# Redistribution of the precomputed gate-projection products and other filler work across the four attention head pairs

A Trainium2 kernel in Tile, reviewed for correctness before it was run.

## The reference

~~~python
import jax, jax.numpy as jnp
from jax import lax
import numpy as np
D_MODEL = 1024
BATCH = 1
SEQ = 1024
DEPTH = 1
N_META = 16
CHUNK = 128
META_PAD = CHUNK - N_META
RET_HEADS = 4
RET_DK = 128
RET_DV = 256
ATT_HEADS = 8
ATT_GROUPS = 2
ATT_HD = 128
WINDOW = 128
ROPE_THETA = 10000.0
EPS = 1e-6
NEG_INF = -1e30
RET_QK = RET_HEADS * RET_DK
RET_V = RET_HEADS * RET_DV
ATT_Q = ATT_HEADS * ATT_HD
ATT_KV = ATT_GROUPS * ATT_HD
IN_SPLIT = (RET_QK, RET_QK, RET_V, RET_V, ATT_Q, ATT_KV, ATT_KV, ATT_Q, D_MODEL, D_MODEL)
D_IN = 2 * RET_QK + 2 * RET_V + 2 * ATT_Q + 2 * ATT_KV + 2 * D_MODEL
kernel_name = "hybrid_retention_swa_encoder_block"
def _rms_norm(x, w):
    xf = x.astype(jnp.float32)
    y = xf * lax.rsqrt(jnp.mean(xf * xf, axis=-1, keepdims=True) + EPS)
    return (y * w.astype(jnp.float32)).astype(x.dtype)
def _split_in(z):
    parts = []
    start = 0
    for size in IN_SPLIT:
        parts.append(z[..., start:start + size])
        start += size
    return parts
def _rotary(t, pos):
    d = t.shape[-1]
    half = d // 2
    inv = ROPE_THETA ** (-jnp.arange(half, dtype=jnp.float32) * 2.0 / d)
    ang = pos[:, None] * inv[None, :]
    cos = jnp.cos(ang)[None, :, None, :]
    sin = jnp.sin(ang)[None, :, None, :]
    tf = t.astype(jnp.float32)
    t1, t2 = tf[..., :half], tf[..., half:]
    return jnp.concatenate([t1 * cos - t2 * sin, t2 * cos + t1 * sin], axis=-1)
def _pad_front(t):
    return jnp.pad(t, ((0, 0), (META_PAD, 0)) + ((0, 0),) * (t.ndim - 2))
def _retention_direction(q, k, v, log_gamma, strict):
    B, L, H, DK = q.shape
    DV = v.shape[-1]
    nc = L // CHUNK
    q = q.reshape(B, nc, CHUNK, H, DK)
    k = k.reshape(B, nc, CHUNK, H, DK)
    v = v.reshape(B, nc, CHUNK, H, DV)
    idx = jnp.arange(CHUNK, dtype=jnp.float32)
    rel = idx[:, None] - idx[None, :]
    vis = (rel > 0) if strict else (rel >= 0)
    decay = jnp.where(vis[None], jnp.exp(jnp.where(vis, rel, 0.0)[None] * log_gamma[:, None, None]), 0.0)
    s = jnp.einsum("bnihd,bnjhd->bnhij", q, k) * decay[None, None]
    inner = jnp.einsum("bnhij,bnjhv->bnihv", s, v)
    k_decay = jnp.exp((CHUNK - 1 - idx)[:, None] * log_gamma[None, :])
    kv = jnp.einsum("bnjhd,bnjhv->bnhdv", k * k_decay[None, None, :, :, None], v)
    chunk_decay = jnp.exp(CHUNK * log_gamma)[None, :, None, None]
    def step(state, kv_c):
        return chunk_decay * state + kv_c, state
    _, s_prev = lax.scan(step, jnp.zeros((B, H, DK, DV), jnp.float32), jnp.moveaxis(kv, 1, 0))
    s_prev = jnp.moveaxis(s_prev, 0, 1)
    q_decay = jnp.exp((idx + 1.0)[:, None] * log_gamma[None, :])
    cross = jnp.einsum("bnihd,bnhdv->bnihv", q * q_decay[None, None, :, :, None], s_prev)
    return (inner + cross).reshape(B, L, H, DV)
def _bidirectional_retention(q, k, v, log_gamma_f, log_gamma_b):
    fwd = _retention_direction(q, k, v, log_gamma_f, False)
    flip = lambda t: jnp.flip(t, axis=1)
    bwd = flip(_retention_direction(flip(q), flip(k), flip(v), log_gamma_b, True))
    return fwd + bwd
def _windowed_sink_attention(q, k, v, sink):
    B, Lp, H, hd = q.shape
    G = k.shape[2]
    R = H // G
    nb = Lp // CHUNK
    qb = q.reshape(B, nb, CHUNK, G, R, hd)
    def band(t):
        tp = jnp.pad(t, ((0, 0), (CHUNK, CHUNK), (0, 0), (0, 0))).reshape(B, nb + 2, CHUNK, G, hd)
        return jnp.concatenate([tp[:, :-2], tp[:, 1:-1], tp[:, 2:]], axis=2)
    kb, vb = band(k), band(v)
    km, vm = k[:, META_PAD:CHUNK], v[:, META_PAD:CHUNK]
    qpos = jnp.arange(Lp).reshape(nb, CHUNK)
    kpos = (jnp.arange(nb)[:, None] - 1) * CHUNK + jnp.arange(3 * CHUNK)[None, :]
    kp = kpos[:, None, :]
    ok = (jnp.abs(qpos[:, :, None] - kp) <= WINDOW) & (kp >= CHUNK) & (kp < Lp)
    scale = ATT_HD ** -0.5
    s_band = jnp.einsum("bnqgrd,bnkgd->bngrqk", qb, kb) * scale
    s_band = jnp.where(ok[None, :, None, None], s_band, NEG_INF)
    s_meta = jnp.einsum("bnqgrd,bmgd->bngrqm", qb, km) * scale
    s = jnp.concatenate([s_band, s_meta], axis=-1)
    sink_l = sink.astype(jnp.float32).reshape(G, R)[None, None, :, :, None, None]
    m = jnp.maximum(jnp.max(s, axis=-1, keepdims=True), sink_l)
    p = jnp.exp(s - m)
    p = p / (jnp.sum(p, axis=-1, keepdims=True) + jnp.exp(sink_l - m))
    o = (jnp.einsum("bngrqk,bnkgd->bnqgrd", p[..., :3 * CHUNK], vb)
         + jnp.einsum("bngrqm,bmgd->bnqgrd", p[..., 3 * CHUNK:], vm))
    return o.reshape(B, Lp, H, hd)
def _hybrid_layer(h, pre_w, w_in, dec_f, dec_b, ret_nw, w_rb, sink, w_ab, w_o, post_w):
    B, T, _ = h.shape
    u = _rms_norm(h, pre_w)
    z = u @ w_in
    rq, rk, rv, rg, aq, ak, av, ag, gr, ga = _split_in(z)
    pos = jnp.arange(T, dtype=jnp.float32)
    rq = _pad_front(_rotary(rq.reshape(B, T, RET_HEADS, RET_DK), pos))
    rk = _pad_front(_rotary(rk.reshape(B, T, RET_HEADS, RET_DK), pos) * (RET_DK ** -0.5))
    rv = _pad_front(rv.reshape(B, T, RET_HEADS, RET_DV).astype(jnp.float32))
    lg_f = jax.nn.log_sigmoid(dec_f.astype(jnp.float32))
    lg_b = jax.nn.log_sigmoid(dec_b.astype(jnp.float32))
    o_r = _bidirectional_retention(rq, rk, rv, lg_f, lg_b)[:, META_PAD:]
    mu = jnp.mean(o_r, axis=-1, keepdims=True)
    var = jnp.mean(jnp.square(o_r - mu), axis=-1, keepdims=True)
    o_r = ((o_r - mu) * lax.rsqrt(var + EPS)).reshape(B, T, RET_V)
    o_r = o_r * ret_nw.astype(jnp.float32) * jax.nn.silu(rg.astype(jnp.float32))
    y_r = o_r.astype(h.dtype) @ w_rb
    aq = _pad_front(_rotary(aq.reshape(B, T, ATT_HEADS, ATT_HD), pos))
    ak = _pad_front(_rotary(ak.reshape(B, T, ATT_GROUPS, ATT_HD), pos))
    av = _pad_front(av.reshape(B, T, ATT_GROUPS, ATT_HD).astype(jnp.float32))
    o_a = _windowed_sink_attention(aq, ak, av, sink)[:, META_PAD:].reshape(B, T, ATT_Q)
    o_a = o_a * jax.nn.silu(ag.astype(jnp.float32))
    y_a = o_a.astype(h.dtype) @ w_ab
    mix = jax.nn.sigmoid(gr) * y_r + jax.nn.sigmoid(ga) * y_a
    out = mix @ w_o
    return h + _rms_norm(out, post_w)
def setup_inputs(seed: int = 0) -> dict:
    key = jax.random.key(seed)
    ks = jax.random.split(key, 12)
    f32 = jnp.float32
    nrm = jax.random.normal
    base_decay = jnp.log(2.0 ** (5.0 + jnp.arange(RET_HEADS, dtype=f32)) - 1.0)
    return {
        "x": nrm(ks[0], (BATCH, SEQ, D_MODEL), f32),
        "meta_tokens": nrm(ks[1], (N_META, D_MODEL), f32),
        "pre_norm_w": 1.0 + 0.02 * nrm(ks[2], (DEPTH, D_MODEL), f32),
        "w_in": nrm(ks[3], (DEPTH, D_MODEL, D_IN), f32) * D_MODEL ** -0.5,
        "ret_decay_fwd": base_decay[None] + 0.1 * nrm(ks[4], (DEPTH, RET_HEADS), f32),
        "ret_decay_bwd": base_decay[None] + 0.1 * nrm(ks[5], (DEPTH, RET_HEADS), f32),
        "ret_norm_w": 1.0 + 0.02 * nrm(ks[6], (DEPTH, RET_V), f32),
        "w_ret_branch": nrm(ks[7], (DEPTH, RET_V, D_MODEL), f32) * RET_V ** -0.5,
        "attn_sink": 0.5 * nrm(ks[8], (DEPTH, ATT_HEADS), f32),
        "w_attn_branch": nrm(ks[9], (DEPTH, ATT_Q, D_MODEL), f32) * ATT_Q ** -0.5,
        "w_out": nrm(ks[10], (DEPTH, D_MODEL, D_MODEL), f32) * D_MODEL ** -0.5,
        "post_norm_w": 1.0 + 0.02 * nrm(ks[11], (DEPTH, D_MODEL), f32),
    }
def reference(x, meta_tokens, pre_norm_w, w_in, ret_decay_fwd, ret_decay_bwd, ret_norm_w,
              w_ret_branch, attn_sink, w_attn_branch, w_out, post_norm_w):
    B = x.shape[0]
    meta = jnp.broadcast_to(meta_tokens.astype(x.dtype)[None], (B, N_META, x.shape[-1]))
    h = jnp.concatenate([meta, x], axis=1)
    for layer in range(DEPTH):
        h = _hybrid_layer(h, pre_norm_w[layer], w_in[layer], ret_decay_fwd[layer], ret_decay_bwd[layer],
                          ret_norm_w[layer], w_ret_branch[layer], attn_sink[layer], w_attn_branch[layer],
                          w_out[layer], post_norm_w[layer])
    return h[:, N_META:]
_drawn_inputs = setup_inputs
def setup_inputs(seed=0):
    import zlib
    import numpy as np
    out = dict(_drawn_inputs(seed))
    spreads = {}
    factors = {}
    for name, (base, spread) in spreads.items():
        noise = np.random.default_rng([zlib.crc32(name.encode()), seed]).standard_normal(out[name].shape)
        drawn = base * np.exp(spread * noise) if base else spread * noise
        out[name] = __import__('jax').numpy.asarray(drawn.astype(out[name].dtype))
    for name, factor in factors.items():
        out[name] = (out[name] * factor).astype(out[name].dtype)
    return out
~~~

## The kernel before

This version passed the check below.

Parts that the change does not touch are left out, as marked.

~~~python
from contextlib import ExitStack
import concourse.bass as bass
import concourse.tile as tile
from concourse import mybir
from concourse._compat import with_exitstack
F32 = mybir.dt.float32
R = mybir.dt.float32r
AF = mybir.ActivationFunctionType
ALU = mybir.AluOpType
D = 1024
SEQ = 1024
NM = 16
T = NM + SEQ
P = 128
KT = D // P
NB = SEQ // P
NH = 4
EPS = 1e-6
SCALE = 128 ** -0.5
PIECES = [(0, 272), (272, 528), (528, 784), (784, 1040)]
HALVES = [(16, 528), (528, 1040)]
MW = 416
FILL = {**{h: (8, 8, 0, 8, 8, 8, 8, 0) for h in range(3)}, 3: (16, 10, 10, 10, 9, 9, 8, 0)}
PRE = {u: (2, 3) if u > 5 else (2,) for u in range(2, 14)}
U_QK, U_V, U_G = 0, 4, 8
U_AK, U_AV, U_AQ, U_AG = 12, 13, 14, 18
U_GR, U_GA = 22, 26
def cols(c):
    return (0, NM) if c == 0 else (NM + P * (c - 1), NM + P * c)
@with_exitstack
def block_kernel(ctx: ExitStack, tc: tile.TileContext, xT, x, w_in, w_rb, w_ab, w_out, vecs, dec, sink,
                 post_w, rope, tab, out):
    nc = tc.nc
    PSUM = bass.MemoryType.PSUM
    keep = ctx.enter_context(tc.tile_pool(name="keep", bufs=1))
    w_stack = ExitStack()
    wp = w_stack.enter_context(tc.tile_pool(name="wp", bufs=1, side="right"))
    ps = ctx.enter_context(tc.tile_pool(name="ps", bufs=1, reuse_waits="tile", space=PSUM))
    dram = ctx.enter_context(tc.tile_pool(name="dram", bufs=1, space=bass.MemoryType.DRAM))
    banks = {"pj": 3, "p1": 2, "p2": 2, "p3": 1}
    def bank(tag, name):
        return ps.tile([P, 512], F32, tag=tag, bufs=banks[tag], name=name)
    pj, p1, p2, p3 = ((lambda name, tag=tag: bank(tag, name)) for tag in banks)
    oTr_d = dram.tile([KT, P, SEQ], F32, tag="oTr", name="oTr_d")
    oTa_d = dram.tile([KT, P, SEQ], F32, tag="oTa", name="oTa_d")
    mx_d = dram.tile([KT, P, SEQ], F32, tag="mx", name="mx_d")
    tg_d = dram.tile([2 * KT, P, SEQ], F32, tag="tg", name="tg_d")
    e_d = {(u, p): dram.tile([P, 512], F32, tag=f"e{u}{p}", name=f"e{u}_{p}") for u in PRE for p in PRE[u]}
    xs_d = {n: dram.tile([4, P, 512], F32, tag=f"xs{n}", name=f"xs{n}") for n in ("T1", "T2", "T3", "T4")}
    pre_d = {n: [dram.tile([P, 4, 512], F32, tag=f"pre{n}{s}", name=f"pre{n}{s}") for s in range(2)]
             for n in ("T1", "T2", "T3", "T4")}
    def mm3(o, ah, al, bh, bl, first, last, free_group=False):
        kw = {"skip_group_check": True} if free_group else {}
        nc.tensor.matmul(o, ah, bh, start=first, stop=False, **kw)
        nc.tensor.matmul(o, al, bh, start=False, stop=False, **kw)
        return nc.tensor.matmul(o, ah, bl, start=False, stop=last, **kw).ins
    def pool_hi(o, i):
        return nc.gpsimd.tensor_scalar(o, i, 1.0, 1.0, op0=ALU.mult, op1=ALU.mult).ins
    def dve_lo(o, i, hi):
        return nc.vector.tensor_tensor(o, i, hi.bitcast(F32), ALU.subtract).ins
    vec = keep.tile([P, 2 * KT], F32, name="vec")
    sinkc = keep.tile([P, 8], F32, name="sinkc")
    nsink = keep.tile([P, 8], F32, name="nsink")
    dtab = keep.tile([P, 28], F32, name="dtab")
    rcol = keep.tile([P, 9], F32, name="rcol")
    rbc = keep.tile([P, T], F32, name="rbc")
    rnw = keep.tile([P, KT], F32, name="rnw")
    mhalf = keep.tile([P, 16], F32, name="mhalf")
    nc.vector.memset(mhalf, -0.5)
    def load_w(src, u, act=False):
        hi, lo = [], []
        for s in range(2):
            raw = keep.tile([P, 4, 256], F32, tag="wr", bufs=2, name=f"wr{u}_{s}")
            nc.sync.dma_start(raw, src[u, :, 4 * s:4 * s + 4, :])
            h = wp.tile([P, 4, 256], R, tag="wh", bufs=4, name=f"wh{u}_{s}")
            l = wp.tile([P, 4, 256], R, tag="wl", bufs=4, name=f"wl{u}_{s}")
            if act:
                nc.scalar.copy(h, raw)
            else:
                pool_hi(h, raw)
            dve_lo(l, raw, h)
            hi.append(h)
            lo.append(l)
        return (lambda k, a, b: hi[k // 4][:, k % 4, a:b]), (lambda k, a, b: lo[k // 4][:, k % 4, a:b])
    big = [[keep.tile([P, 4, T], R, name=f"big{i}_{s}") for i in range(2)] for s in range(2)]
# ... lines 86 to 96 left out
    xm = wp.tile([P, KT, 2 * 32], R, name="xm")
# ... lines 98 to 102 left out
    def projT(w, c, name, meta=None, between=None):
# ... lines 104 to 115 left out
        for k in range(KT):
            done = mm3(t[0:b - a, 0:256], xh[k][:, a:b], xl[k][:, a:b], wh(k, 0, 256), wl(k, 0, 256), k == 0,
                       k == KT - 1, between is not None)
            if between:
                with tc.issue_after(done):
                    between(k)
        return t
    ra_stack = ExitStack()
    ra = ra_stack.enter_context(tc.tile_pool(name="ra", bufs=1, reuse_waits="tile"))
    ident = ra.tile([P, P], F32, name="ident")
    cr = ra.tile([P, T], F32, name="cr")
    sr = ra.tile([P, T], F32, name="sr")
    def rope_evac(t, a, b, o, nm):
        n = b - a
        m1 = ra.tile([P, 512], F32, tag="m1", bufs=2, name=f"m1_{nm}")
        m2 = ra.tile([P, 512], F32, tag="m2", bufs=2, name=f"m2_{nm}")
# ... lines 132 to 136 left out
    DT = ra.tile([P, NH, P], F32, name="DT")
    tabt = ra.tile([P, 3 * P + 5], F32, name="tabt")
    idx = tabt[:, 3 * P:3 * P + 5]
    mask = ra.tile([P, MW], F32, name="mask")
    warm = ra.tile([P, 1], F32, name="warm")
    ones, onef = (ra.tile([P, 2], t, name=n) for n, t in (("ones", R), ("onef", F32)))
    dect, neg, na, e, e2, s_, ss, acc, lg = (ra.tile([P, 8], F32, name=n) for n in (
        "dect", "neg", "na", "e", "e2", "s_", "ss", "acc", "lg"))
    ecst, ex = (ra.tile([P, 28], F32, name=n) for n in ("ecst", "ex"))
    ms, r2 = (ra.tile([P, 9], F32, name=n) for n in ("ms", "r2"))
    qd = ra.tile([P, 2 * NH, NB], F32, name="qd")
    kdr = ra.tile([P, 2 * NH, 9], F32, name="kdr")
# ... lines 149 to 177 left out
    def decay_table(hs):
        for h in hs:
            t = ra.tile([P, P], F32, tag="rw", bufs=3, name=f"dd{h}")
# ... lines 181 to 184 left out
    def evac_qk0(*pieces):
        if 0 not in qk:
            qk[0] = [], ra.tile([P, 4, 272], F32, tag="kp", bufs=2, name="kr0")
        q, kt = qk[0]
        for i in pieces:
# ... lines 190 to 192 left out
            else:
                o = ra.tile([P, 512], F32, tag="q", bufs=6, name=f"qr0_{i}")
                q.append(o)
            rot = rope_evac(t, a, b, o, f"qk0_{i}")
        return rot
    with tc.tile_pool(name="setup", bufs=1, reuse_waits="tile") as st:
        xr = [st.tile([P, T], F32, tag="xr", bufs=KT, name=f"xr{k}") for k in range(KT)]
        wt = [], []
        raws = []
        for i in range(2):
            raws.append(keep.tile([P, 4, 256], F32, tag="wr", bufs=2, name=f"wr0_{i}"))
            for j, lst in enumerate(wt):
                lst.append(wp.tile([P, 4, 256], R, tag="wl" if j else "wh", bufs=4, name=f"w0_{i}_{j}"))
# ... lines 206 to 214 left out
        nc.scalar.dma_start(xr[0][:, 0:528], xT[0, :, 0:528])
        with tc.issue_after(nc.scalar.activation(warm, warm, AF.Exp).ins):
            nc.scalar.dma_start(dect, dec.partition_broadcast(P))
            nc.scalar.dma_start(idx, tab[:, MW + 3 * P:])
# ... lines 219 to 249 left out
        for k in range(KT):
            t = xr[k]
            parts = [(0, 528), (528, T)] if k == 0 else [(0, T)]
            for a, b in parts:
                nc.scalar.activation(xh[k][:, a:b], t[:, a:b], AF.Copy, scale=vec[:, k:k + 1])
                with tc.issue_after(sums[k - 2] if k > 3 else exponents) if k > 2 else ExitStack():
                    low = nc.vector.scalar_tensor_tensor(xl[k][:, a:b], t[:, a:b], vec[:, k:k + 1],
                                                         xh[k][:, a:b].bitcast(F32), op0=ALU.mult, op1=ALU.subtract)
            if k == 2:
                with tc.issue_after(low.ins):
                    decays()
                    decay_series()
                    exponents = decay_exponents()
                decay_columns()
            if k == 0:
                with tc.issue_after(low.ins), tc.issue_after(raised[1]):
                    exponentials()
                    nc.gpsimd.tensor_tensor(e, ecst[:, 0:8], na, ALU.pow)
            if k == 1:
                third()
            if k == 3:
                with tc.issue_after(exponents):
                    fifth()
            qk0_mm(k)
            squares.append(st.tile([P, T], F32, tag="sq", bufs=4, name=f"sq{k}"))
            nc.scalar.activation(squares[k], t, AF.Square)
            if k > 1:
                with tc.issue_after(exponents if k == 2 else low.ins):
                    add_square(k - 1)
        with tc.issue_after(low.ins):
            pack_meta()
            wv0 = load_w(w_in, U_V, act=True)
        add_square(KT - 1)
        with tc.issue_after(sums[KT - 1]):
            rotated = evac_qk0(0)
        sq = squares[-1]
        sqh, sql = (st.tile([P, T], R, name=n) for n in ("sqh", "sql"))
        nc.scalar.copy(sqh, sq)
        with tc.issue_after(rotated):
            split = dve_lo(sql, sq, sqh)
        pms = p1("pms")
        def sums_by_rows(k):
            for c in (k, 8)[:1 + k // 7]:
                a, b = cols(c)
                for i, t in enumerate((sqh, sql)):
                    nc.tensor.matmul(pms[0:b - a, 2 * c:2 * c + 2], t[:, a:b], ones, start=i == 0, stop=i == 1)
        with tc.issue_after(split):
            rotated = evac_qk0(1)
        vmeta0 = ra.tile([P, 272], F32, tag="ak", bufs=2, name="vmeta0")[0:NM, 0:256]
        first = [projT(wv0, 0, "pv0_0", vmeta0), projT(wv0, 1, "pv0_1"), projT(wv0, 2, "pv0_2", None, sums_by_rows)]
    with tc.issue_after(rotated):
        turned = evac_qk0(4)
    with tc.issue_after(turned):
        nc.vector.tensor_scalar(ms[0:NM, 0:1], pms[0:NM, 0:1], 1.0 / D, EPS, op0=ALU.mult, op1=ALU.add)
        nc.vector.tensor_scalar(ms[:, 1:9], pms[:, 2:18].rearrange("p (c e) -> p c e", e=2)[:, :, 0], 1.0 / D, EPS,
# ... lines 305 to 316 left out
    def row_factors(cs):
        t = p1(f"rb{cs[0]}")
        base = cols(cs[0])[0]
        for c in cs:
            a, b = cols(c)
            n = b - a
            rw = ra.tile([P, P], F32, tag="rw", bufs=3, name=f"rw{c}")
# ... lines 324 to 337 left out
    def cdb(h):
        return dtab[:, 24 + h:25 + h]
    va_stack = ExitStack()
    va = va_stack.enter_context(tc.tile_pool(name="va", bufs=1, reuse_waits="tile"))
    vraw = va.tile([P, NB, 256], F32, name="vraw")
    vm = va.tile([P, 256], R, name="vm")
    vmt = va.tile([NM, 256], F32, name="vmt")
    r_stack = ExitStack()
    rp = r_stack.enter_context(tc.tile_pool(name="rp", bufs=1, reuse_waits="tile"))
    def gen_qk(h):
        w = load_w(w_in, U_QK + h)
        q, kt = [], ra.tile([P, 4, 272], F32, tag="kp", bufs=2, name=f"kr{h}")
# ... lines 350 to 354 left out
        for i, (a, b) in enumerate(HALVES):
            t = yield from proj(w, 0, a, b, f"pq{h}_{i}")
            o = ra.tile([P, 512], F32, tag="q", bufs=6, name=f"qr{h}_{i}")
            rope_evac(t, a, b, o, f"q{h}_{i}")
            q.append(o)
            yield
    pend = []
    def retention(h, fill):
        q, kt = qk[h]
        qh, ql = [], []
        for i in range(2):
            a = rp.tile([P, 512], R, tag="qh", bufs=2, name=f"qh{h}_{i}")
            b = rp.tile([P, 512], R, tag="ql", bufs=2, name=f"ql{h}_{i}")
            qh.append(a)
            ql.append(b)
        wv = wv0 if h == 0 else load_w(w_in, U_V + h)
        kvb = [None] + [rp.tile([P, 256], F32, tag="kvb", bufs=NB - 1, name=f"kvb{h}_{c}") for c in range(1, NB)]
        op = [rp.tile([P, 256], F32, tag="op", bufs=NB, name=f"op{h}_{c}") for c in range(NB)]
        vmeta = rp.tile([NM, 256], F32, tag="vmeta", bufs=2, name=f"vmeta{h}")
# ... lines 374 to 384 left out
        def stage1(c):
            n = NM if c == 0 else P
            pv = first.pop(0) if first else projT(wv, c, f"pv{h}_{c}", vmeta)
            vh = rp.tile([P, 256], R, tag="vh", bufs=4, name=f"vh{h}_{c}")
            vl = rp.tile([P, 256], R, tag="vl", bufs=4, name=f"vl{h}_{c}")
# ... lines 390 to 396 left out
            for d in ("f", "b"):
                if d == "f" and c > 7 or d == "b" and c < 2:
                    continue
                sc = kd_(h, c, n) if d == "f" else kd_(NH + h, c, n)
                a = rp.tile([P, P], R, tag="kh" + d, bufs=2, name=f"kh{d}{h}_{c}")
                b = rp.tile([P, P], R, tag="kl" + d, bufs=2, name=f"kl{d}{h}_{c}")
# ... lines 403 to 407 left out
            if c > 0:
                sd = rp.tile([P, P], F32, tag="sd", bufs=3, name=f"sd{h}_{c}")
                a = rp.tile([P, P], R, tag="sh", bufs=3, name=f"sh{h}_{c}")
                b = rp.tile([P, P], R, tag="sl", bufs=3, name=f"sl{h}_{c}")
# ... lines 412 to 416 left out
        def split_state(sr_, nm):
            a = rp.tile([P, 256], R, tag="Sh", bufs=2, name=f"Sh{nm}")
            b = rp.tile([P, 256], R, tag="Sl", bufs=2, name=f"Sl{nm}")
# ... lines 420 to 422 left out
        def stage2(c):
# ... lines 424 to 434 left out
            if "f" in kd:
                a, b = kd["f"]
                mm3(pk[:, 0:256], a[0:n], b[0:n], vh[0:n], vl[0:n], True, True)
                new = rp.tile([P, 256], F32, tag="S", bufs=2, name=f"Sf{h}_{c}")
# ... lines 439 to 452 left out
        for c in range(9):
            if c < 8:
                stage1(c + 1)
            if c == 1:
                while pend:
                    pend.pop(0)()
            if h == 0 and c == 4:
                pins.extend((state["v"], state["vl"], state["S"]))
            if h == NH - 1 and 1 < c < 6:
                with tc.issue_after(state["vl"]):
                    turn_factors(*PIECES[c - 2])
            if h < NH - 1 and c == 4:
                with tc.issue_after(state["vl"]):
                    decay_table((h + 1,))
            if h == 1 and c in (2, 4, 6):
                with tc.issue_after(state["v"]):
                    row_factors({2: (0, 1, 2), 4: (3, 4, 5), 6: (6, 7, 8)}[c])
            stage2(c)
        ost = [None]
        def finish(c):
# ... lines 473 to 476 left out
            if c % 2 == 0:
                ost[0] = rp.tile([P, 2, 256], F32, tag="ost", bufs=2, name=f"ost{h}_{c}")
# ... lines 479 to 485 left out
        for c in range(NB, 0, -1):
            o = op[c - 1]
            if c > 1:
                nxt = kvb[c - 1]
                if c < NB:
                    nxt = rp.tile([P, 256], F32, tag="S", bufs=2, name=f"Sb{h}_{c}")
# ... lines 492 to 499 left out
            bs = rp.tile([P, 6], F32, tag="bs", bufs=2, name=f"bs{h}_{c}")
            mv = rp.tile([P, 2], F32, tag="mv", bufs=2, name=f"mv{h}_{c}")
            rs = rp.tile([P, 1], F32, tag="rs", bufs=2, name=f"rs{h}_{c}")
# ... lines 503 to 508 left out
            if c < NB:
                with tc.issue_after(near):
                    state["n", c + 1]()
            if c < 8:
                with ExitStack() as behind:
                    for p in pins:
                        behind.enter_context(tc.issue_after(p))
                    fill(KT)
            if c < NB - 1:
# ... lines 518 to 533 left out
    def split_q(hp, e_, i):
        o = aq[hp][e_, i]
        h, l = (aw.tile([P, 512], R, tag=f"aq{t}", bufs=4, name=f"aq{t}{hp}_{i}{e_}") for t in "hl")
# ... lines 537 to 539 left out
    def gen_aq(hp, i):
# ... lines 541 to 544 left out
        for e_ in range(2):
            t = yield from proj(wq[hp], P * e_, a, b, f"paq{hp}_{i}{e_}")
            o = ra.tile([P, 512], F32, tag="q", bufs=6, name=f"aq{hp}_{i}{e_}")
# ... lines 548 to 552 left out
    def gen_ak(g):
        if not wak:
            wak.append(load_w(w_in, U_AK))
        kh, kl = (ra.tile([P, 4, 272], R, tag="kp", bufs=2, name=f"kT{s}{g}") for s in "hl")
        kT[g] = (kh, kl)
        for i, (a, b) in enumerate(PIECES):
            t = yield from proj(wak[0], P * g, a, b, f"pak{g}_{i}")
            o = ra.tile([P, 272], F32, tag="ak", bufs=2, name=f"akr{g}_{i}")
# ... lines 561 to 569 left out
    SUMS = ("T1", (0, 0), (0, 1), (0, 0)), ("T3", (0, 1), (1, 1), (0, 1)), ("T2", (1, 1), (1, 1), (0, 0)), (
        "T4", (1, 0), (1, 0), (1, 1))
    def sum_row(k):
        x = {}
        for i in range(2):
            t = keep.tile([P, 4, 256], F32, tag="wr", bufs=2, name=f"xs{i}{k}").rearrange("p a b -> p (a b)")
# ... lines 576 to 587 left out
    def pre_split(k, behind):
        x = w.pop(k)
        for n, o, a, b in SUMS:
            with tc.issue_after(behind):
                nc.vector.tensor_tensor(x[o], x[a], x[b], ALU.subtract)
            h, l = (stage(f"w{n}{k}{e_}", s, R) for s, e_ in enumerate("hl"))
# ... lines 594 to 599 left out
    def gen_pre(u):
        g = nc.vector.tensor_tensor
        n = P * len(PRE[u])
        raw = [keep.tile([P, 4, 256], F32, tag="wr", bufs=2, name=f"we{u}_{j}") for j in range(len(PRE[u]))]
        for j, t in enumerate(reversed(raw)):
# ... lines 605 to 611 left out
        h = wp.tile([P, 4, 256], R, tag="wh", bufs=4, name=f"weh{u}")[:, :, 0:n]
        l = wp.tile([P, 4, 256], R, tag="wl", bufs=4, name=f"wel{u}")[:, :, 0:n]
        nc.scalar.copy(h, t[:, :, 0:n])
        dve_lo(l, t[:, :, 0:n], h)
        for p in PRE[u]:
# ... lines 617 to 623 left out
            o = ra.tile([P, 512], F32, tag=f"m{p - 1}", bufs=2, name=f"e{u}_{p}")
            nc.scalar.copy(o, b)
            nc.sync.dma_start(e_d[u, p], o)
            yield
    def pieces(gen, n):
        for _ in range(n):
            yield next(gen)
    def all_pre():
        for u in PRE:
            yield from gen_pre(u)
    pre = all_pre()
    with tc.issue_after(normed):
        evac_qk0(2)
        decay_table((0,))
        evac_qk0(3, 5)
    for h in range(NH):
        fill, drain = filler([gen_qk(h + 1), pieces(pre, (4, 4, 8)[h])] if h < 3 else [gen_ak(0), pieces(pre, 8), gen_aq(0, 0)])
        if h == 0:
            with tc.issue_after(normed):
                nc.vector.tensor_tensor(qd, rcol[:, 1:9].unsqueeze(1).to_broadcast([P, 2 * NH, NB]),
                                        dtab[:, 8:16].unsqueeze(2).to_broadcast([P, 2 * NH, NB]), ALU.mult)
        with tc.issue_after(rotated):
            retention(h, fill)
            drain()
# ... lines 648 to 651 left out
    B = {"B11": [big[s][0][:, :, half[0]] for s in range(2)], "T1": [big[s][0][:, :, half[1]] for s in range(2)],
         "B21": [big[s][1][:, :, half[0]] for s in range(2)], "B22": [big[s][1][:, :, half[1]] for s in range(2)]}
    PROD = {1: ("A11", "B11"), 2: ("A12", "B21"), 3: ("S4", "B22"), 4: ("A22", "T4"), 5: ("S1", "T1"),
            6: ("S2", "T2"), 7: ("S3", "T3")}
    free = ["pj"] * 3
    POST = {2: (0, 0), 7: (1, 1), 3: (0, 1), 4: (1, 0)}
    last = "o", 3, 4
    sub, mul, add = ALU.subtract, ALU.mult, ALU.add
    def stage(name, j=0, dt=F32):
        return (yp if j else lp).tile([P, 512], dt, tag=f"sg{int(j)}", bufs=8 if j else 7, name=name)
    def gtile(name):
        return gp.tile([P, 512], F32, tag="g", bufs=6, name=name)
# ... lines 664 to 667 left out
    class Phase:
        def __init__(self, nm, seq, load, post, fetch=None, apart=(), early=(), pre={}):
            self.nm, self.load, self.post, self.fetch, self.pre = nm, load, post, fetch, pre
            self.seq = [(u, p) for u, p in seq if p not in pre.get(u, ())]
            self.apart, self.early = apart, early
            self.raw, self.s, self.ops, self.u, self.e = {}, {}, {}, {}, {}
# ... lines 674 to 679 left out
        def raw_tile(self, u, j):
            t = (lp if u % 2 else keep).tile([P, 4, 256], F32, tag="wr", bufs=2, name=f"wr{self.nm}{u}_{j}")
            self.raw[u, j] = t
            return t
        def split(self, u, p, src):
            h, l = (lp.tile([P, 4, P], R, tag=t, bufs=LEAD, name=f"{t}{self.nm}{u}_{p}") for t in ("lh", "ll"))
# ... lines 686 to 688 left out
        def prepare(self, u, p):
            if self.cur is not None and u // 2 != self.cur:
                self.raw = {}
            self.cur = u // 2
            g = nc.vector.tensor_tensor
            made = {1: 2, 6: 3}.get(p)
            if made not in self.pre.get(u, ()):
                made = None
            for q in (p, made):
                if self.fetch and q in POST and u not in self.early:
                    self.fetch(u, *POST[q])
            if made:
# ... lines 701 to 704 left out
            elif p == 7:
                t = lp.tile([P, 4, P], F32, tag="st", bufs=3, name=f"st{self.nm}{u}S3")
                g(t, self.block(u, "A11"), self.block(u, "A21"), sub)
                self.split(u, 7, t)
            elif p == 5:
                t = self.s[u] = lp.tile([P, 4, P], F32, tag="st", bufs=3, name=f"st{self.nm}{u}S")
# ... lines 711 to 713 left out
            elif p == 6:
                t = self.s[u]
                self.split(u, 6, t)
                if u in self.early or 3 in self.pre.get(u, ()):
                    del self.s[u]
                else:
                    g(t, self.block(u, "A12"), t, sub)
            elif u in self.early:
                t = lp.tile([P, 4, P], F32, tag="st", bufs=3, name=f"st{self.nm}{u}S4")
# ... lines 723 to 728 left out
        def product(self, u, p):
# ... lines 730 to 741 left out
            for k in range(4):
                mm3(t, h[:, k], l[:, k], bh[:, k], bl[:, k], new and k == 0, k == 3, True)
            self.combine(u, p, st)
        def last_product(self, u, p):
# ... lines 746 to 748 left out
            for a in (0, 256):
                t = bank(free.pop(0), f"b{self.nm}{u}_{p}_{a}")
                s = slice(a, a + 256)
                for k in range(4):
                    mm3(t[:, 0:256], h[:, k], l[:, k], bh[:, k, s], bl[:, k, s], k == 0, k == 3)
                with tc.high_priority(200):
                    nc.vector.tensor_tensor(o[:, s], o[:, s], t[:, 0:256], ALU.add)
                    o_tail(o, a)
        def combine(self, u, p, st):
            def new(tag):
                return (lp if tag == "c1" else yp).tile([P, 512], F32, tag=tag, bufs=2, name=f"{tag}{self.nm}{u}")
# ... lines 760 to 765 left out
            def done(at):
                free.append(st[at][1])
            apart, early = u in self.apart, u in self.early
            if p == 1:
                copy("c1")
                e = self.e.pop((u, 2), None)
                if e is not None:
                    nc.vector.tensor_tensor(st["c1"], st["c1"], e, add)
                    self.post(u, 0, 0, st["c1"])
            elif p == 6 and (u, 3) in self.e:
                st["u2"] = new("u2")
                plus(st["u2"], self.e.pop((u, 3)), "X")
# ... lines 778 to 781 left out
            elif p == 6:
# ... lines 783 to 788 left out
                if early:
                    plus(st["u2"], st["u2"], "V")
                    done("V")
                    self.post(u, 0, 1, plus(st["u2"], st["u2"], "Y"))
            elif p == 7 and not apart:
                copy("u3")
                if (self.nm, u) == last[:2]:
                    done("X")
            elif p == 3 and (self.nm, u) == last[:2]:
                self.post(u, 0, 1, plus(st["u2"], st["u2"], "V"))
                done("V")
            elif p == 3 and not early:
                self.post(u, 0, 1, plus(new("c5") if apart else st["u2"], st["u2"], "Y"))
                done("Y")
            elif p == 4 and apart:
                self.post(u, 1, 0, plus(st["u2"], st["u2"], "W"))
                done("W")
            elif p == 4:
                self.post(u, 1, 0, st["X"][0], new("c5"))
                done("X")
            if "u3" in st and "Y" in st and "c22" not in st:
                st["c22"] = plus(new("c5") if (self.nm, u) == last[:2] else st["u3"], st["u3"], "Y")
                self.post(u, 1, 1, st["c22"])
                if early or 3 in self.pre.get(u, ()) or (self.nm, u) == last[:2]:
                    done("Y")
    LEAD = 6
    ORDER = (1, 5, 6, 2, 7, 3, 4)
# ... lines 816 to 867 left out
    def run(phases):
        jobs = [(ph, u, p) for ph, _ in phases for u, p in ph.seq]
        hooks, i = {}, 0
        for ph, src in phases:
            i += len(ph.seq)
            if src:
                hooks.update({i + j: f for j, f in refill(ph.nm, src).items()})
# ... lines 875 to 878 left out
        for i, (ph, u, p) in enumerate(jobs):
            while n < min(i + LEAD, len(jobs)):
                q, u_, p_ = jobs[n]
                q.prepare(u_, p_)
# ... lines 883 to 902 left out
    def z_post(u, i, j, o, to=None):
# ... lines 904 to 916 left out
        def gated():
            nc.vector.tensor_tensor(to, to, v, mul)
            nc.sync.dma_start(d, to)
        late.append(gated)
    def kept(br, u, j):
        return br and j and u > 1
    def y_fetch(br):
        def fetch(u, i, j):
# ... lines 925 to 958 left out
    def o_post(u, i, j, o, to=None):
# ... lines 960 to 963 left out
        if r not in rows:
            rows[r] = (gp.tile([P, 3], F32, tag="ms2", bufs=4, name=f"ms2_{r}"), [], [])
            if u == 3:
                xres[i] = (lp if i else keep).tile([P, 4, 256], F32, tag="wr", bufs=2, name=f"xres{i}")
# ... lines 968 to 972 left out
        if u == 3:
            nc.vector.tensor_tensor(to, o, pw[:, s], mul)
            o = xres[i]
        parts.append((s, to, o))
        if len(parts) == 2:
            o_out(r)
    def square(r, m2, c, o):
# ... lines 980 to 982 left out
        if not m1:
            m1.append(gp.tile([P, 1], F32, tag="ms1", bufs=4, name=f"ms1_{r}"))
# ... lines 985 to 997 left out
    def o_tail(o, a):
# ... lines 999 to 1002 left out
        if a:
            parts.append((slice(0, 512), o, xres[1]))
            o_out(3)
    seq = [(u, p) for p in (1, 7, 5, 6, 2, 3, 4) for u in (0, 1)]
# ... lines 1007 to 1009 left out
    steps = run([(Phase("z", sequence(16, (1, 3, 2, 5, 6, 7, 4)), w_loader(w_in, gates), z_post, z_fetch,
                        early=(0, 1), pre=PRE),
                  act_src(oTr_d)),
                 (Phase("r", sequence(4), w_loader(w_rb), y_post(0), y_fetch(0)), act_src(oTa_d)),
                 (Phase("a", sequence(4), w_loader(w_ab), y_post(1), y_fetch(1)), act_src(w_out)),
                 (ph_o, None)])
    a_stack = ExitStack()
    aw = w_stack.enter_context(tc.tile_pool(name="aw", bufs=1, reuse_waits="tile", side="right"))
    ap = a_stack.enter_context(tc.tile_pool(name="ap", bufs=1, reuse_waits="tile"))
    pm = [ap.tile([P, 256], R, name=f"pm{i}") for i in range(2)]
    for t in (vm, pm[0], pm[1]):
        nc.vector.memset(t.bitcast(F32), 0.0)
    def gen_av():
        w = load_w(w_in, U_AV)
        for c in range(9):
# ... lines 1025 to 1033 left out
            if c % 2 == 0:
                yield
    scored, softmax, stored, values = [], [], [], {}
    def attention(hp, fill):
        g = hp // 2
# ... lines 1039 to 1043 left out
        def vsplit(b):
            a_ = ap.tile([P, P], R, tag="vh", bufs=NB, name=f"vh{hp}_{b}")
            b_ = ap.tile([P, P], R, tag="vl", bufs=NB, name=f"vl{hp}_{b}")
# ... lines 1047 to 1050 left out
        def stage1(n):
# ... lines 1052 to 1067 left out
            nm_ = ap.tile([P, 2], F32, tag="nm", bufs=3, name=f"nm{hp}_{n}")
            den = ap.tile([P, 2], F32, tag="den", bufs=3, name=f"den{hp}_{n}")
            pt = []
            for e_ in range(2):
# ... lines 1072 to 1075 left out
                s = p2(f"ps{hd}_{n}")
                scored.append(mm3(s[:, 0:wid], a_, b_, kh[:, start:start + wid], kl[:, start:start + wid], True, True))
                if n == 0:
                    raw[e_] = aw.tile([P, 401], F32, tag=f"raw{e_}", bufs=1, name=f"raw{hd}")
                    nc.vector.tensor_copy(raw[e_][:, 0:1], nsink[:, hd:hd + 1])
                p = ap.tile([P, 401], F32, tag="p", bufs=4, name=f"p{hd}_{n}")
                nc.vector.tensor_tensor_reduce(raw[e_][:, 1:1 + wid], s[:, 0:wid], mask[:, mo:mo + wid], -SCALE,
                                               nsink[:, hd:hd + 1], ALU.add, ALU.min, nm_[:, e_:e_ + 1])
                nc.scalar.activation(p[:, 0:1 + wid], raw[e_][:, 0:1 + wid], AF.Exp, scale=-1.0,
                                     bias=nm_[:, e_:e_ + 1], accum_out=den[:, e_:e_ + 1])
                pt.append(p[:, 1:401])
            softmax.append(nc.vector.reciprocal(den, den).ins)
            for e_ in range(2):
                if hp == 3 and n > 5:
                    softmax.append(nc.scalar.activation(pt[e_][:, 0:wid], pt[e_][:, 0:wid], AF.Copy,
                                                        scale=den[:, e_:e_ + 1]).ins)
                    continue
                nc.gpsimd.tensor_scalar(pt[e_][:, 0:wid], pt[e_][:, 0:wid], den[:, e_:e_ + 1], 1.0, op0=ALU.mult,
                                        op1=ALU.mult)
            st1[n] = (pt, blocks, moff)
        def stage2(n):
            pt, blocks, moff = st1.pop(n)
            t1 = p1(f"pt1_{hp}_{n}")
            for j in range(2):
                for e_ in range(2):
                    o = blocks[j][1]
                    nc.tensor.transpose(t1[:, 256 * j + P * e_:256 * j + P * e_ + P], pt[e_][:, o:o + P], ident)
            t2 = p1(f"pt2_{hp}_{n}")
            for e_ in range(2):
                nc.tensor.transpose(t2[0:NM, P * e_:P * e_ + P], pt[e_][:, moff:moff + NM], ident)
            if len(blocks) > 2:
                for e_ in range(2):
                    o = blocks[2][1]
                    nc.tensor.transpose(t2[:, 256 + P * e_:256 + P * e_ + P], pt[e_][:, o:o + P], ident)
            ah = ap.tile([P, 512], R, tag="pah", bufs=2, name=f"pah{hp}_{n}")
            al = ap.tile([P, 512], R, tag="pal", bufs=2, name=f"pal{hp}_{n}")
            nc.scalar.copy(ah, t1)
            dve_lo(al, t1, ah)
            m = pm[n % 2]
            nc.scalar.copy(m[0:NM], t2[0:NM, 0:256])
            nc.scalar.copy(m[64:64 + NM], t2[0:NM, 0:256])
            dve_lo(m[32:32 + NM], t2[0:NM, 0:256], m[0:NM])
            bl = []
            for j in range(2):
                bl.append((blocks[j][0], ah[:, 256 * j:256 * j + 256], al[:, 256 * j:256 * j + 256]))
            if len(blocks) > 2:
                bh_ = ap.tile([P, 256], R, tag="pbh", bufs=1, name=f"pbh{hp}_{n}")
                bl_ = ap.tile([P, 256], R, tag="pbl", bufs=1, name=f"pbl{hp}_{n}")
                nc.scalar.copy(bh_, t2[:, 256:512])
                dve_lo(bl_, t2[:, 256:512], bh_)
                bl.append((blocks[2][0], bh_, bl_))
            st2[n] = (bl, m)
        def stage3(n):
            bl, m = st2.pop(n)
            po = p3(f"po{hp}_{n}")
            for j, (b, h_, l_) in enumerate(bl):
                mm3(po[:, 0:256], vs[b][0], vs[b][1], h_, l_, j == 0, False)
            nc.tensor.matmul(po[:, 0:256], vm[0:80, P * g:P * g + P], m[0:80], start=False, stop=True)
            if n % 2 == 0:
                oa[0] = ap.tile([P, 2, 256], F32, tag="oa", bufs=2, name=f"oa{hp}_{n}")
            o0 = P * (n % 2)
            nc.scalar.copy(oa[0][:, :, o0:o0 + P], po[:, 0:256].rearrange("p (e t) -> p e t", e=2))
            if n % 2:
                stored.append(nc.sync.dma_start(
                    oTa_d[2 * hp:2 * hp + 2, :, P * (n - 1):P * (n + 1)].rearrange("e p t -> p e t"), oa[0]).ins)
        stage1(0)
        for n in range(NB):
            if n < NB - 1:
                stage1(n + 1)
            if n == NB - 2:
                if hp == 3:
                    with tc.issue_after(scored[-1]):
                        fill(FILL[hp][n])
                yield
            stage2(n)
            if hp < 3 or n < NB - 2:
                with tc.issue_after(scored[-5]) if hp == 3 and n else ExitStack():
                    fill(FILL[hp][n])
            if hp in (1, 2) and n in (2, 5):
                sum_row(2 * hp - 2 + n // 3)
            if n >= NB - 2:
                yield
            stage3(n)
    for _ in gen_av():
        pass
    def x_to_out():
        with tc.issue_after(stored[0]):
            for r in (0, 4, 6):
                nc.sync.dma_start(out[P * r:P * r + 2 * P], x[P * r:P * r + 2 * P])
    def fills(hp):
        l = [gen_aq(hp, 1)]
        if hp == 2:
            l.insert(0, gen_ak(1))
        if hp < 3:
            l.append(gen_aq(hp + 1, 0))
        else:
            l.append(pre)
        return l
    del wak[:]
    for hp in range(4):
        fill, drain = filler(fills(hp))
        if hp == 2:
            fill(4 * KT)
        i = attention(hp, fill)
        if hp < 3:
            for _ in i:
                pass
            drain()
        if hp == 0:
            x_to_out()
    next(i)
    w_stack.close()
    lp = ctx.enter_context(tc.tile_pool(name="lp", bufs=1, reuse_waits="tile", side="right"))
    with tc.issue_after(softmax[-3]), tc.issue_after(softmax[-1]):
        next(steps)
    next(i)
    next(steps)
    next(steps)
    get_sum("T1")
    next(i)
    next(steps)
    for _ in i:
        pass
    a_stack.close()
    va_stack.close()
    ra_stack.close()
    free.extend(["p1", "p1", "p2", "p2", "p3"])
    yp, gp, yt = (ctx.enter_context(tc.tile_pool(name=n, bufs=1, reuse_waits="tile")) for n in ("yp", "gp", "yt"))
    for n in ("T2", "T3", "T4"):
        B[n] = [yt.tile([P, 4, 512], R, name=f"{n}{s}")[:, :, :] for s in range(2)]
    for n in ("T2", "T3", "T4"):
        get_sum(n)
        next(steps)
    for _ in steps:
        pass
def _constants():
    import numpy as np
    f = np.float32
    half = 64
    inv = (f(10000.0) ** (-np.arange(half, dtype=f) * f(2.0) / f(128.0))).astype(f)
    pos = np.arange(T, dtype=f)
    ang = pos[:, None] * inv[None, :]
    c, s = np.cos(ang).T.astype(f), np.sin(ang).T.astype(f)
    rope = np.stack([np.concatenate([c, c], 0), np.concatenate([s, -s], 0)])
    j = np.arange(P)
    prev = np.where(j[None, :] >= j[:, None], 0.0, -1e30)
    nxt = np.where(j[None, :] <= j[:, None], 0.0, -1e30)
    z = np.zeros((P, 144))
    rel = j[None, :] - j[:, None]
    idx = np.stack([127 - j, j, j + 1, 128 - j, np.maximum(15 - j, 0)], 1)
    tab = np.concatenate([prev, z, nxt, z[:, :16], np.eye(P), np.maximum(rel, 0), np.maximum(-rel, 0), idx], 1)
    return np.ascontiguousarray(rope), np.ascontiguousarray(tab.astype(f))
def arrange(inputs):
    import numpy as np
    i = {k: np.asarray(v) for k, v in inputs.items()}
    con = np.ascontiguousarray
    def units(w, order):
        n = w.shape[1]
# ... lines 1234 to 1256 left out
_OUT = ((SEQ, D), "float32")
def kernel(**inputs):
# ... lines 1259 to 1263 left out
    for name, a in arrange(inputs).items():
        arrays[f"in_{name}_dram"] = a
        args.append(nc.dram_tensor(f"in_{name}_dram", a.shape, mybir.dt.from_np(a.dtype), kind="ExternalInput").ap())
    args.append(nc.dram_tensor("out_0_dram", _OUT[0], mybir.dt.from_np(np.dtype(_OUT[1])), kind="ExternalOutput").ap())
    with tile.TileContext(nc, schedule_with_timeline_sim=True) as tc:
        block_kernel(tc, *args)
    r = run_bass_kernel_spmd(nc, [arrays], core_ids=[0])
    return r.results[0]["out_0_dram"].reshape(1, SEQ, D)
~~~

## The change

The precomputed z-products from `gen_pre` used to pile up in the last head pair. This version spreads them over all four with `pieces(pre, (8, 12, 4, 32)[hp])`, so the TensorEngine has even filler between softmax steps. `FILL` is resized to match each pair's step total. Fills are now queued behind `scored[-5]` in every head pair once enough scores exist, so filler does not delay the score matmuls.

~~~diff
--- before.py
+++ after.py
@@ -19,9 +19,9 @@
 SCALE = 128 ** -0.5
 PIECES = [(0, 272), (272, 528), (528, 784), (784, 1040)]
 HALVES = [(16, 528), (528, 1040)]
 MW = 416
-FILL = {**{h: (8, 8, 0, 8, 8, 8, 8, 0) for h in range(3)}, 3: (16, 10, 10, 10, 9, 9, 8, 0)}
+FILL = (6, 5, 5, 5, 5, 5, 5, 4), (6, 6, 6, 6, 5, 5, 5, 5), (6, 5, 5, 4, 4, 4, 4, 4), (7, 7, 7, 7, 6, 6, 8)
 PRE = {u: (2, 3) if u > 5 else (2,) for u in range(2, 14)}
 U_QK, U_V, U_G = 0, 4, 8
 U_AK, U_AV, U_AQ, U_AG = 12, 13, 14, 18
 U_GR, U_GA = 22, 26
@@ -1148,9 +1148,9 @@
                         fill(FILL[hp][n])
                 yield
             stage2(n)
             if hp < 3 or n < NB - 2:
-                with tc.issue_after(scored[-5]) if hp == 3 and n else ExitStack():
+                with tc.issue_after(scored[-5]) if len(scored) > 4 else ExitStack():
                     fill(FILL[hp][n])
             if hp in (1, 2) and n in (2, 5):
                 sum_row(2 * hp - 2 + n // 3)
             if n >= NB - 2:
@@ -1162,15 +1162,13 @@
         with tc.issue_after(stored[0]):
             for r in (0, 4, 6):
                 nc.sync.dma_start(out[P * r:P * r + 2 * P], x[P * r:P * r + 2 * P])
     def fills(hp):
-        l = [gen_aq(hp, 1)]
+        l = [gen_aq(hp, 1), pieces(pre, (8, 12, 4, 32)[hp])]
         if hp == 2:
             l.insert(0, gen_ak(1))
         if hp < 3:
             l.append(gen_aq(hp + 1, 0))
-        else:
-            l.append(pre)
         return l
     del wak[:]
     for hp in range(4):
         fill, drain = filler(fills(hp))
~~~

## The check

The check is the build for the chip, then a run in the instruction-level simulator with its race detector on. The run must end, and the outputs must be finite and agree with the reference within bounds. The ways it can end:

A. it passes
B. a data race: two accesses to the same memory (SBUF, PSUM or DRAM) that nothing orders, a PSUM bank conflict among them
C. a semaphore race: a wait that different increments can meet, or an increment or clear that is not ordered with a wait and can change what the wait sees
D. deadlock or hang: instructions wait on each other for ever, whether the build finds the cycle, the simulator stops, or the run times out
E. NaN or inf turns up in an output or on the way
F. wrong values: finite, but they differ from the reference by more than the check allows
G. a read of memory that was never written or still holds another tile's data, or an access out of bounds
H. the build refuses the kernel: no space, an operand or instruction that the hardware rules do not allow, or a check of the builder such as low-precision accumulation
I. the chip stops the program with an error

## The review, before the run

**Step counts.** `PRE` gives 4 units with one product and 8 with two, so 20 products. The old last pair ran 16+10+10+10+9+9+8 = 72 steps. That equals 16 for `gen_aq(3, 1)` plus 56, and retention had already used 4+4+8+8 = 24. The total is therefore 80, or 4 steps per product.

The new shares are 24+8+12+4+32 = 80, so `pieces` should not hit an exhausted generator. The `FILL` rows sum to 40 = 16+8+16, 44 = 16+12+16, 36 = 16+4+16 (after `fill(4 * KT)` consumes `gen_ak(1)`), and 48 = 16+32. All match.

**Indexing.** `FILL[3]` has 7 entries. Pair 3 reads n = 0..5 after `stage2` and n = 6 in the `NB - 2` branch, which is safe.

**Queries in time.** `stage1(4)` is traced at n = 3, before that trip's fill. By then 16, 18, 16 and 21 steps have run, and the old rows also gave 16 for pairs 0–2. This is safe.

**`scored[-5]`.** `len(scored) > 4` protects the first trip. At trip n, up to n = 6, the entry is the second score of block n-1, or of the previous pair's block 7 when n = 0. These edges alone point forward.

**PSUM.** Shares are multiples of 4, so each stops at a product's end and no accumulation group stays open between pairs. Banks and start/stop flags are unchanged.

**Staging and DRAM.** `wr` raws are consumed when a unit's weights are split. `e_d` tiles are each written once, and all 20 are written before `steps` starts. No new hazard there.

**Weight slots `wh` and `wl`, four each.** These are shared by `load_w` (two of each per call) and `gen_pre` (one of each per unit, used by every product in `PRE[u]`). In code order:
- Retention finishes units 2–6, and pair 0 finishes unit 7.
- Pair 1 takes 12 steps: both products of unit 8 and only the first of unit 9. `weh9` and `wel9` therefore stay live.
- Pair 1 then runs `gen_aq(2, 0)`, which loads `wq[2]`: two more slots, needed again by `gen_aq(2, 1)`.
- Pair 2 starts with `l.insert(0, gen_ak(1))`. `del wak[:]` has emptied `wak`, so `load_w(w_in, U_AK)` runs and needs two more slots.

The live set is 1 + 2 + 2 = 5 tiles against `bufs=4`, in both tags. The first half of the key weights gets the last slot and the second half must wait for a release.

Neither release can come first:
- `weh9` is released by unit 9's second product, in `pieces(pre, 4)` of pair 2. After 16 steps of `gen_aq(2, 1)` it falls at n = 3, behind `scored[-5]`, a score of pair 2's block 2.
- `gen_aq(2, 1)` releases `wq[2]` only in its second projection. Its steps after the first six are queued behind pair 2's scores.

Pair 2 has `g = hp // 2` = 1, so its scores read `kT[1]`. `gen_ak(1)` produces it by contracting over all eight k-tiles, including `hi[k // 4]` for the half without a slot.

The cycle is: key weights, then `kT[1]`, then scores, then filler, then slot release, then key weights. Reordering cannot break it, because the slots go in code order and the other edges are data dependencies and explicit queue edges.

The previous version avoided this. Retention's shares ended on whole units and the rest ran in pair 3, so at `gen_ak(1)` only `wq[2]` and the key weights were live, exactly four tiles.

**Least trusted place.** The 12/4 split across pairs 1 and 2. What remains uncertain is the unseen bodies of `filler`, `gen_aq` and the product loop. The sums support sequential consumption, one `load_w` per head pair and 4 steps per product.

**Numerics.** The same products are computed in the same order within each, so no value change is expected.

Chances: A 12%, B 1%, C 1%, D 79%, E 0.5%, F 1%, G 1.5%, H 3.5%, I 0.5%.

Forecast: D.

## The result

The version deadlocked.

~~~text
DeadlockException: Deadlock detected!
Tile wh12_1_6274 (needed by I-6276, InstTensorScalarPtr from kernel.py::58) is waiting for a slot of tag 'wh' of pool 'wp' (bufs=4); all of that tag's slots are held by weh9_6012, wh12_0_6268, wh16_0_6034, wh16_1_6040.
Tile xs12_6679 (needed by I-6680, InstDMACopy from kernel.py::576) is waiting for a slot of tag 'wr' of pool 'keep' (bufs=2); all of that tag's slots are held by wr12_1_6272, xs02_6676.
Tile raw6_7076 (needed by I-7077, InstTensorCopy from kernel.py::1080) is waiting for a slot of tag 'raw0' of pool 'aw' (bufs=1); all of that tag's slots are held by raw4_6442.
Tile raw7_7089 (needed by I-7090, InstTensorCopy from kernel.py::1080) is waiting for a slot of tag 'raw1' of pool 'aw' (bufs=1); all of that tag's slots are held by raw5_6455.
Tile pak1_3_6390 (needed by I-6391, InstMatmult from kernel.py::54) is waiting for a slot of tag 'pj' of pool 'ps' (bufs=3); all of that tag's slots are held by pak1_0_6280, pak1_1_6322, pak1_2_6356.
If the tiles on a line above must be live at the same time, raise bufs= for their tag or give some of them another tag.
  line 1266, in kernel: with tile.TileContext(nc, schedule_with_timeline_sim=True) as tc:
~~~

## The repair

A later version passed the same check. Against the failing version:

~~~diff
--- before.py
+++ after.py
@@ -14,19 +14,19 @@
 P = 128
 KT = D // P
 NB = SEQ // P
 NH = 4
 EPS = 1e-6
 SCALE = 128 ** -0.5
 PIECES = [(0, 272), (272, 528), (528, 784), (784, 1040)]
 HALVES = [(16, 528), (528, 1040)]
 MW = 416
-FILL = (6, 5, 5, 5, 5, 5, 5, 4), (6, 6, 6, 6, 5, 5, 5, 5), (6, 5, 5, 4, 4, 4, 4, 4), (7, 7, 7, 7, 6, 6, 8)
+FILL = (6, 5, 5, 5, 5, 5, 5, 4), (6,) * 8, (6, 5, 5, 4, 4, 4, 4, 0), (7, 7, 7, 7, 6, 6, 8)
 PRE = {u: (2, 3) if u > 5 else (2,) for u in range(2, 14)}
 U_QK, U_V, U_G = 0, 4, 8
 U_AK, U_AV, U_AQ, U_AG = 12, 13, 14, 18
 U_GR, U_GA = 22, 26
 def cols(c):
     return (0, NM) if c == 0 else (NM + P * (c - 1), NM + P * c)
 @with_exitstack
 def block_kernel(ctx: ExitStack, tc: tile.TileContext, xT, x, w_in, w_rb, w_ab, w_out, vecs, dec, sink,
                  post_w, rope, tab, out):
@@ -1157,19 +1157,19 @@
                 yield
             stage3(n)
     for _ in gen_av():
         pass
     def x_to_out():
         with tc.issue_after(stored[0]):
             for r in (0, 4, 6):
                 nc.sync.dma_start(out[P * r:P * r + 2 * P], x[P * r:P * r + 2 * P])
     def fills(hp):
-        l = [gen_aq(hp, 1), pieces(pre, (8, 12, 4, 32)[hp])]
+        l = [gen_aq(hp, 1), pieces(pre, (8, 16, 0, 32)[hp])]
         if hp == 2:
             l.insert(0, gen_ak(1))
         if hp < 3:
             l.append(gen_aq(hp + 1, 0))
         return l
     del wak[:]
     for hp in range(4):
         fill, drain = filler(fills(hp))
         if hp == 2:
~~~

## Which parts matter

Each of these was run through the same check:

- only the part of the repair at lines 23 to 23 (from `FILL = (6, 5, 5, 5, 5, 5, 5, 4), (6, 6, 6, 6, 5, 5, 5, 5), (6, 5, 5, 4`) of the failing version: deadlocked, as before
- only the part of the repair at lines 1166 to 1166 (from `l = [gen_aq(hp, 1), pieces(pre, (8, 12, 4, 32)[hp])]`) of the failing version: passed the check

## Why

**The lines.** `l = [gen_aq(hp, 1), pieces(pre, (8, 12, 4, 32)[hp])]` cuts the product stream between pairs 1 and 2 in the middle of a unit. The tags `wh` and `wl` have `bufs=4`. Each `load_w` call takes two slots of each. Each `gen_pre` unit takes one of each and keeps it for every product in `PRE[u]`.

**Where the cut falls.** `PRE` holds 20 products and the shares sum to 80 steps, so one product is 4 steps. Retention takes 24 steps, which covers units 2 to 6. Pair 0 takes 8, which is unit 7. Pair 1 takes 12: both products of unit 8 and only the first of unit 9. The second product of unit 9 is left to pair 2.

**Code order of the `wh` tiles.**
1. Pair 1 writes `weh9`.
2. `gen_aq(2, 0)`, last in pair 1's list, goes with `wh16_0` and `wh16_1` (U_AQ + 2 = 16). `gen_aq(2, 1)` reads them again.
3. Pair 2's `fill(4 * KT)` runs `gen_ak(1)`. Since `del wak[:]` emptied the list, it calls `load_w(w_in, U_AK)`. `wh12_0` takes the fourth slot, and `wh12_1` finds none.

The message's first `Tile` line names exactly these four holders. The waiting instruction, at `kernel.py::58`, is an `InstTensorScalarPtr`, which fits the `tensor_scalar` in `pool_hi`.

**Why no holder lets go.**
- `wh12_0` is needed by every projection of `gen_ak(1)`. Each of them contracts over all k-tiles and so also needs `wh12_1`.
- `gen_aq(2, 1)` frees `wh16_*` only in its second projection. It takes 16 steps, 6+5+5 at n = 0, 1, 2.
- `weh9` is freed by unit 9's second product, 4 steps at n = 3.

From n = 1 of pair 2 on, the `scored[-5]` behind which the filler matmuls are queued is a score of pair 2. At n = 3 that is the second score of pair 2's block 2. It reads `kT[1]`, which `gen_ak(1)` cannot finish.

The message also shows a shorter block. `pak1_0` to `pak1_2` fill all three `pj` banks and `pak1_3` waits. `gen_aq(2, 1)` goes through the same `proj`. If `proj` always draws from `pj`, its tiles come after `pak1_3` in that tag's order.

**The other lines of the message follow from this.** `wr12_1` cannot be read until `wh12_1` has a slot, so it keeps a `wr` slot from `xs12`. `raw4` and `raw5` of pair 2 wait for scores, so pair 3's `raw6` and `raw7` wait behind them.

**The repair.** The shares become `(8, 16, 0, 32)`. Pair 1 now finishes units 8 and 9, so `weh9` dies without needing any pair 2 work. At `gen_ak(1)` only `wh16_0`, `wh16_1`, `wh12_0` and `wh12_1` are live, which is four. This removes the over-subscription itself and does not merely quiet the check.

That line alone passed. The new `FILL` alone still deadlocked, so the new `FILL` is neither needed nor enough for the cure. It only refits the rows to the new totals: 16+16+16 = 48 and 16+0+16 = 32. With the old rows, pair 1 is 4 short and pair 2 is 4 over, and that run still passed.

The wider `issue_after` condition stays in the repaired version, so it is not enough to cause the deadlock by itself.

**Not settled.**
- Whether the 12/4 split would deadlock without the wider `issue_after` (not run). The bank that a `gen_pre` product uses is among the lines left out.
- Whether `bufs=5` on both tags would fit and pass (not run). `wl` has the same count of five, though the message names only `wh`.

## On a chip

The build found the deadlock, so no program reached a chip and the simulator did not run either. It is not a mere quirk of the checker: with the slots going in code order, the code's own dependencies leave no order in which the fifth weight tile gets a slot. The Trainium skill's "Debugging Trainium Hangs" page lists an unsatisfiable set of dependencies as a cause of hangs on the chip.

## The review in hindsight

The review was right, and its cause is the one the message reports. The deciding step was "only the first of unit 9. `weh9` and `wel9` therefore stay live", followed by "The live set is 1 + 2 + 2 = 5 tiles against `bufs=4`". Turning step shares into products and units, and then adding up the weight tiles live when `gen_ak(1)` reloads, gave the exact holders of `wh`. It also checked that the previous version had exactly four live at `gen_ak(1)`.

One part was thinner than it could have been. The review closed the cycle only through the scores and `scored[-5]`, and passed over PSUM with "Banks and start/stop flags are unchanged." `banks = {"pj": 3, ...}`, the four `PIECES` and the shared `proj` call suggest a shorter stop: three unfinished key projections can fill `pj` before any query projection in pair 2's filler starts. That did not change the verdict.

## What to carry to other kernels

When work from a generator is cut into shares, convert each share into whole resource lifetimes, not just step totals. A share that ends between two uses of one tile carries that tile's slot into the next section. At each boundary, add up the live tiles of every shared tag and compare the sum with `bufs`, then ask whether each holder's last use depends on the tile that is waiting. Here the totals matched perfectly with the cut at 12/4, and moving it to a unit's end, 16/0, made the kernel pass.
